# Slot counts of the SBUF working tiles in the feed-forward stages of a two-layer trunk with seven-product block matmuls

A Trainium2 kernel in Tile, reviewed for correctness before it was run.

## The reference

~~~python
import jax, jax.numpy as jnp
from jax import lax
import numpy as np
D_MODEL = 1024
BATCH = 1
SEQ = 1024
DEPTH = 2
CHUNK = 64
POOL_WINDOWS = (2, 4, 8, 16)
POOL_GROUPS = len(POOL_WINDOWS)
D_POOL = D_MODEL // 2
POOL_GW = D_POOL // POOL_GROUPS
D_CONV = D_MODEL // 2
CONV_WIDTH = 31
D_IN_EVEN = D_POOL + 2 * D_CONV
D_MIX_EVEN = D_POOL + D_CONV
SGU_LEN = 2 * CHUNK
SGU_HEADS = 4
D_SGU = D_MODEL
SGU_HD = D_SGU // SGU_HEADS
D_FF = 2816
FFN_CONV_WIDTH = 3
N_EVEN = (DEPTH + 1) // 2
N_ODD = DEPTH // 2
EPS = 1e-6
kernel_name = "pool_conformer_sgu_convffn_hybrid"
def rms_norm(x, g):
    xf = x.astype(jnp.float32)
    y = xf * lax.rsqrt(jnp.mean(xf * xf, axis=-1, keepdims=True) + EPS)
    return (y * g.astype(jnp.float32)).astype(x.dtype)
def layer_norm(x, g, b):
    xf = x.astype(jnp.float32)
    mu = jnp.mean(xf, axis=-1, keepdims=True)
    xc = xf - mu
    var = jnp.mean(xc * xc, axis=-1, keepdims=True)
    y = xc * lax.rsqrt(var + EPS) * g.astype(jnp.float32) + b.astype(jnp.float32)
    return y.astype(x.dtype)
def causal_dwconv(x, w, b):
    k, c = w.shape
    y = lax.conv_general_dilated(
        x, w.astype(x.dtype)[:, None, :], window_strides=(1,), padding=[(k - 1, 0)],
        dimension_numbers=("NWC", "WIO", "NWC"), feature_group_count=c)
    return y + b.astype(x.dtype)
def multiscale_pool_residual(u):
    s = u.shape[1]
    uf = u.astype(jnp.float32)
    cs = jnp.pad(jnp.cumsum(uf, axis=1), ((0, 0), (1, 0), (0, 0), (0, 0)))
    pos = jnp.arange(s)
    outs = []
    for g, w in enumerate(POOL_WINDOWS):
        c = cs[:, :, g]
        lower = jnp.pad(c, ((0, 0), (w - 1, 0), (0, 0)))[:, :s]
        cnt = jnp.minimum(pos + 1, w).astype(jnp.float32)[None, :, None]
        outs.append((c[:, 1:] - lower) / cnt)
    pooled = jnp.stack(outs, axis=2)
    return (pooled - uf).astype(u.dtype)
def pool_conv_mixer(h, w_in, pool_w, pool_scale, conv_w, conv_b, cn_g, cn_b, w_out):
    bsz, s, _ = h.shape
    z = h @ w_in
    za = z[..., :D_POOL]
    zb_val = z[..., D_POOL:D_POOL + D_CONV]
    zb_gate = z[..., D_POOL + D_CONV:]
    pa = multiscale_pool_residual(za.reshape(bsz, s, POOL_GROUPS, POOL_GW))
    ya = jnp.einsum("bsgc,gcd->bsgd", pa, pool_w).reshape(bsz, s, D_POOL) * pool_scale
    gl = zb_val * jax.nn.sigmoid(zb_gate)
    yb = jax.nn.silu(layer_norm(causal_dwconv(gl, conv_w, conv_b), cn_g, cn_b))
    return jnp.concatenate([ya, yb], axis=-1) @ w_out
def sgu_mixer(h, w_in, vn_g, vn_b, w_s, b_s, w_out):
    bsz, s, _ = h.shape
    z = jax.nn.gelu(h @ w_in, approximate=False)
    u, v = jnp.split(z, 2, axis=-1)
    v = layer_norm(v, vn_g, vn_b)
    n = s // SGU_LEN
    v = v.reshape(bsz, n, SGU_LEN, SGU_HEADS, SGU_HD)
    mask = jnp.tril(jnp.ones((SGU_LEN, SGU_LEN), dtype=bool))
    ws = jnp.where(mask[None], w_s, jnp.zeros_like(w_s)).astype(v.dtype)
    sv = jnp.einsum("hqp,bnphd->bnqhd", ws, v) + b_s.T.astype(v.dtype)[None, None, :, :, None]
    return (u * sv.reshape(bsz, s, D_SGU)) @ w_out
def conv_ffn(h, w_up, conv_w, conv_b, w_down):
    z = causal_dwconv(h @ w_up, conv_w, conv_b)
    a, g = jnp.split(z, 2, axis=-1)
    return (jax.nn.silu(g) * a) @ w_down
def setup_inputs(seed: int = 0) -> dict:
    key = jax.random.key(seed)
    ks = iter(jax.random.split(key, 32))
    def nrm(shape, scale):
        return jax.random.normal(next(ks), shape, jnp.float32) * scale
    def gain(shape):
        return 1.0 + nrm(shape, 0.02)
    return {
        "x": nrm((BATCH, SEQ, D_MODEL), 1.0),
        "ev_w_in": nrm((N_EVEN, D_MODEL, D_IN_EVEN), D_MODEL ** -0.5),
        "ev_pool_w": nrm((N_EVEN, POOL_GROUPS, POOL_GW, POOL_GW), POOL_GW ** -0.5),
        "ev_pool_scale": gain((N_EVEN, D_POOL)),
        "ev_conv_w": nrm((N_EVEN, CONV_WIDTH, D_CONV), CONV_WIDTH ** -0.5),
        "ev_conv_b": nrm((N_EVEN, D_CONV), 0.02),
        "ev_cn_g": gain((N_EVEN, D_CONV)),
        "ev_cn_b": nrm((N_EVEN, D_CONV), 0.02),
        "ev_w_out": nrm((N_EVEN, D_MIX_EVEN, D_MODEL), D_MIX_EVEN ** -0.5),
        "od_w_in": nrm((N_ODD, D_MODEL, 2 * D_SGU), D_MODEL ** -0.5),
        "od_vn_g": gain((N_ODD, D_SGU)),
        "od_vn_b": nrm((N_ODD, D_SGU), 0.02),
        "od_w_s": nrm((N_ODD, SGU_HEADS, SGU_LEN, SGU_LEN), SGU_LEN ** -0.5),
        "od_b_s": nrm((N_ODD, SGU_HEADS, SGU_LEN), 0.02),
        "od_w_out": nrm((N_ODD, D_SGU, D_MODEL), D_SGU ** -0.5),
        "ffn_w_up": nrm((DEPTH, D_MODEL, 2 * D_FF), D_MODEL ** -0.5),
        "ffn_conv_w": nrm((DEPTH, FFN_CONV_WIDTH, 2 * D_FF), FFN_CONV_WIDTH ** -0.5),
        "ffn_conv_b": nrm((DEPTH, 2 * D_FF), 0.02),
        "ffn_w_down": nrm((DEPTH, D_FF, D_MODEL), D_FF ** -0.5),
        "mix_norm_g": gain((DEPTH, D_MODEL)),
        "ffn_norm_g": gain((DEPTH, D_MODEL)),
        "final_norm_g": gain((D_MODEL,)),
    }
def reference(x, ev_w_in, ev_pool_w, ev_pool_scale, ev_conv_w, ev_conv_b, ev_cn_g, ev_cn_b,
              ev_w_out, od_w_in, od_vn_g, od_vn_b, od_w_s, od_b_s, od_w_out,
              ffn_w_up, ffn_conv_w, ffn_conv_b, ffn_w_down,
              mix_norm_g, ffn_norm_g, final_norm_g):
    for l in range(DEPTH):
        h = rms_norm(x, mix_norm_g[l])
        i = l // 2
        if l % 2 == 0:
            x = x + pool_conv_mixer(h, ev_w_in[i], ev_pool_w[i], ev_pool_scale[i],
                                    ev_conv_w[i], ev_conv_b[i], ev_cn_g[i], ev_cn_b[i],
                                    ev_w_out[i])
        else:
            x = x + sgu_mixer(h, od_w_in[i], od_vn_g[i], od_vn_b[i], od_w_s[i], od_b_s[i],
                              od_w_out[i])
        x = x + conv_ffn(rms_norm(x, ffn_norm_g[l]), ffn_w_up[l], ffn_conv_w[l],
                         ffn_conv_b[l], ffn_w_down[l])
    return rms_norm(x, final_norm_g)
_first_inputs = setup_inputs
def setup_inputs(seed=0):
    import zlib
    import numpy as np
    out = dict(_first_inputs(seed))
    spreads = {}
    factors = {'ev_pool_scale': 4.755,
     'ev_conv_b': 3.378,
     'ev_cn_g': 5.334,
     'ev_cn_b': 6.501,
     'od_vn_g': 8.0,
     'od_vn_b': 8.0,
     'od_b_s': 5.919,
     'ffn_conv_b': 3.22,
     'mix_norm_g': 3.075,
     'ffn_norm_g': 3.156,
     'final_norm_g': 2.753}
    for name, (base, spread) in spreads.items():
        noise = np.random.default_rng([zlib.crc32(name.encode()), seed]).standard_normal(out[name].shape)
        drawn = base * np.exp(spread * noise) if base else spread * noise
        out[name] = __import__('jax').numpy.asarray(drawn.astype(out[name].dtype))
    for name, factor in factors.items():
        out[name] = (out[name] * factor).astype(out[name].dtype)
    return out
_drawn_inputs = setup_inputs
def setup_inputs(seed=0):
    import zlib
    import numpy as np
    out = dict(_drawn_inputs(seed))
    spreads = {}
    factors = {'ev_cn_g': 16.396,
     'ev_cn_b': 14.254,
     'od_vn_g': 42.027,
     'od_vn_b': 41.798,
     'od_b_s': 31.504,
     'final_norm_g': 20.642,
     'ev_pool_scale': 3.537,
     'ffn_conv_b': 3.458,
     'ffn_norm_g': 3.464}
    for name, (base, spread) in spreads.items():
        noise = np.random.default_rng([zlib.crc32(name.encode()), seed]).standard_normal(out[name].shape)
        drawn = base * np.exp(spread * noise) if base else spread * noise
        out[name] = __import__('jax').numpy.asarray(drawn.astype(out[name].dtype))
    for name, factor in factors.items():
        out[name] = (out[name] * factor).astype(out[name].dtype)
    return out
~~~

## The kernel before

This version deadlocked:

~~~text
DeadlockException: Deadlock detected!
Tile r_u0_1_1_2475 (needed by I-2476, InstDMACopy from kernel.py::377) is waiting for a slot of tag 'raw' of pool 'ffn0' (bufs=3); all of that tag's slots are held by r_u0_0_0_2320, r_u0_0_1_2473, r_u0_1_0_2322.
If the tiles on a line above must be live at the same time, raise bufs= for their tag or give some of them another tag.
  line 863, in kernel: with tile.TileContext(nc, schedule_with_timeline_sim=True) as tc:
~~~

~~~python
from contextlib import ExitStack, contextmanager, nullcontext
import numpy as np
import concourse.bass as bass
import concourse.tile as tile
from concourse import mybir
from concourse._compat import with_exitstack
from concourse.masks import make_identity
F32 = mybir.dt.float32
F32R = mybir.dt.float32r
BF16 = mybir.dt.bfloat16
AF = mybir.ActivationFunctionType
ALU = mybir.AluOpType
PSUM = bass.MemoryType.PSUM
P = 128
D = 1024
S = 1024
HS = S // 2
KT = D // P
DP = 512
WINDOWS = (2, 4, 8, 16)
CW = 31
DFF = 2816
NF = DFF // P
NB = 2
PAD = 32
NSIDE = (9, 6, 8, 12)
LEAD = 6
LN0 = (36, 10, 4)
LN1 = (8, 10, 5)
WARM = 9
N0LAG = (20, 33)
NORM_LAG = ((8, 10), (6, 3), (7, 2), (0, 0))
EPS = 1e-6
COLS = {}
_n = 0
for _name, _w in (
    ("mix_g", 2 * KT),
    ("ffn_g", 2 * KT),
    ("fin_g", KT),
    ("pool_scale", 4),
    ("conv_w", 4 * CW),
    ("conv_b", 4),
    ("cn_g", 4),
    ("cn_b", 4),
    ("vn_g", KT),
    ("vn_b", KT),
    ("fconv_w", 2 * 3 * 2 * NF),
    ("fconv_b", 2 * 2 * NF),
):
    COLS[_name] = _n
    _n += _w
NCOLS = _n
@with_exitstack
def trunk_kernel(ctx: ExitStack, tc: tile.TileContext, a: dict, out: bass.AP):
    nc = tc.nc
    xT, cols_d = a["xT"], a["cols"]
    const = ctx.enter_context(tc.tile_pool(name="const", bufs=1))
    xpool = ctx.enter_context(tc.tile_pool(name="xpool", bufs=1))
    actp = ctx.enter_context(tc.tile_pool(name="actp", bufs=28))
    npool = ctx.enter_context(tc.tile_pool(name="npool", bufs=2))
    tiny = ctx.enter_context(tc.tile_pool(name="tiny", bufs=2))
    now = {}
    @contextmanager
    def stage(name, psum):
        with (
            tc.tile_pool(name=name, bufs=1, reuse_waits="tile") as mp,
            tc.tile_pool(name=f"ps_{name}", bufs=psum, space=PSUM, reuse_waits="tile") as pp,
        ):
            now.update(mp=mp, pp=pp)
            yield mp
    def ps(name):
        return now["pp"].tile([P, HS], F32, tag="pp", name=name)
    def ps2(name):
        return [ps(f"{name}_{h}") for h in range(2)]
    def width(h):
        return HS if h < 2 else HS // 2
    def half(h):
        lo = h * HS if h < 2 else HS + (h - 2) * HS // 2
        return slice(lo, lo + width(h))
    pend = []
    def later(n, fn):
        pend.append([n, fn])
    def tick(n=1):
        for p in pend:
            p[0] -= n
        while True:
            due = [p for p in pend if p[0] <= 0]
            if not due:
                return
            pend.remove(due[0])
            due[0][1]()
    zero = const.tile([P, HS], BF16, name="zero")
    nc.vector.memset(zero, 0.0)
    ident = const.tile([P, P], F32, name="ident")
    make_identity(nc, ident)
    ones = const.tile([P, 1], F32, name="ones")
    nc.vector.memset(ones, 1.0)
    mean_c = const.tile([P, 1], F32, name="mean_c")
    nc.vector.memset(mean_c, 1.0 / DP)
    mhalf = const.tile([P, 4], F32, name="mhalf")
    nc.vector.memset(mhalf, -0.5)
    inv_cnt = const.tile([P, 16], F32, name="inv_cnt")
    for t in range(16):
        nc.gpsimd.memset(inv_cnt[:, t : t + 1], 1.0 / (t + 1))
    table = const.tile([P, 1], F32, name="table")
    nc.scalar.activation(table, ones, AF.Sigmoid)
    g0 = const.tile([P, KT], F32, name="g0")
    nc.scalar.dma_start(g0, cols_d[:, COLS["mix_g"] : COLS["mix_g"] + KT])
    cols = const.tile([P, NCOLS], F32, name="cols")
    def col(name, i):
        c = COLS[name] + i
        return cols[:, c : c + 1]
    def split(src, H, L, leng=None):
        made = nc.scalar.copy(H, src)
        (leng or nc.gpsimd).tensor_tensor(L, src, H.bitcast(F32), op=ALU.subtract)
        return made
    def load_split(src_ap, shape, name, leng=None):
        mp = now["mp"]
        raw = mp.tile(shape, F32, tag="wr", name=f"r_{name}", bufs=2)
        nc.sync.dma_start(raw, src_ap)
        H = mp.tile(shape, F32R, tag="wh", name=f"H_{name}", bufs=4)
        L = mp.tile(shape, F32R, tag="wh", name=f"L_{name}", bufs=4)
        split(raw, H, L, leng)
        return H, L
    def wtile(w_d, name, leng=None):
        return load_split(w_d, [P, KT, P], name, leng=leng)
    def mm3(outs, wH, wL, xs, first, last):
        for o, (xH, xL) in zip(outs, xs):
            nc.tensor.matmul(o, wH, xH, start=first, stop=False)
            nc.tensor.matmul(o, wH, xL, start=False, stop=False)
        for o, (xH, xL) in zip(outs, xs):
            nc.tensor.matmul(o, wL, xH, start=False, stop=last)
        tick(sum(o.shape[-1] for o in outs) / HS)
    def gemm_half(o, W, act, h, ks=range(KT)):
        for k in ks:
            mm3([o], W[0][:, k], W[1][:, k], [act[k][h]], k == 0, k == KT - 1)
    def gemm(W, act, name):
        pt = ps2(f"p_{name}")
        for k in range(KT):
            mm3(pt, W[0][:, k], W[1][:, k], act[k], k == 0, k == KT - 1)
        return pt
    def gemm_pair(Ws, act, name):
        pts = [[None, None] for _ in range(2)]
        for h in range(2):
            for i in range(2):
                pts[i][h] = ps(f"p_{name}{i}_{h}")
                gemm_half(pts[i][h], Ws[i], act, h)
        return pts
    def token_sums(st, srcs):
        for tb in range(srcs[0].shape[-1] // P):
            for i, s in enumerate(srcs):
                nc.tensor.matmul(
                    st[:, tb : tb + 1],
                    s[:, tb * P : (tb + 1) * P],
                    ones,
                    start=i == 0,
                    stop=i == len(srcs) - 1,
                )
    def rstd(st, n, scale, name):
        v = tiny.tile([P, n], F32, tag="v", name=f"v_{name}")
        nc.vector.tensor_scalar(v, st[:, :n], scale, EPS, op0=ALU.mult, op1=ALU.add)
        r = tiny.tile([P, n], F32, tag="r", name=f"r_{name}")
        nc.gpsimd.tensor_tensor(r, v, mhalf[:, :n], op=ALU.pow)
        return r
    def bcast(r, name):
        st = ps(f"bc_{name}")
        n = r.shape[-1]
        for tb in range(n):
            nc.tensor.matmul(
                st[:, tb * P : (tb + 1) * P],
                r[:, tb : tb + 1].broadcast_to([P, P]),
                ident,
                start=True,
                stop=True,
            )
        return st[:, : n * P]
    x = [xpool.tile([P, S], F32, name=f"x{k}") for k in range(KT)]
    class Norm:
        def __init__(self, gname, goff, name, pool=npool, tags=("acc", "sq")):
            self.g, self.off, self.name, self.pool, self.tags = gname, goff, name, pool, tags
            self.acc = [{} for _ in range(4)]
        def feed(self, k, h, eng=nc.vector):
            n = f"{self.name}{k}{h}"
            acc = self.acc[h]
            sq = self.pool.tile([P, width(h)], F32, tag=self.tags[eng in acc], name=f"sq_{n}", bufs=2)
            nc.scalar.activation(sq, x[k][:, half(h)], AF.Square)
            if eng in acc:
                eng.tensor_tensor(acc[eng], acc[eng], sq, op=ALU.add)
            else:
                acc[eng] = sq
        def apply(self, h, fn, d0, d1):
            n = f"{self.name}{h}"
            def stats():
                st = ps(f"st_{n}")
                token_sums(st, list(self.acc[h].values()))
                r = rstd(st, width(h) // P, 1.0 / D, n)
                later(d1, lambda: fn(h, bcast(r, n)))
            later(d0, stats)
        def to(self, act):
            def fn(h, rb):
                for k in range(KT):
                    hf = npool.tile([P, HS], F32, tag="hf", name=f"hf_{self.name}{k}{h}", bufs=3)
                    nc.vector.scalar_tensor_tensor(
                        hf, x[k][:, half(h)], col(self.g, self.off + k), rb, op0=ALU.mult, op1=ALU.mult
                    )
                    H, L = act_half(act, k, h)
                    split(hf, H, L, nc.vector if k % 2 == 0 else nc.gpsimd)
            return fn
    def new_act(n):
        return [[None, None] for _ in range(n)]
    def act_half(act, k, h):
        t = actp.tile([P, 2, HS], F32R, tag="act", name=f"act{k}{h}")
        act[k][h] = [t[:, i] for i in range(2)]
        return act[k][h]
    def out_proj(w_d, act, nxt, fin, name, order=range(KT)):
        for h in range(2):
            for m in range(KT):
                W = wtile(w_d[m], f"{name}{m}_{h}")
                o = ps(f"po_{name}{h}{m}")
                for i, k in enumerate(order):
                    mm3([o], W[0][:, k], W[1][:, k], [act[k][h]], i == 0, i == KT - 1)
                nc.vector.tensor_tensor(x[m][:, half(h)], o, x[m][:, half(h)], op=ALU.add)
                nxt.feed(m, h)
            nxt.apply(h, fin, *NORM_LAG[h])
    def new_set():
        return actp.tile([P, 2, HS], F32R, tag="act", name="set")
    def put_set(sets, p, src, leng):
        t = new_set()
        nc.scalar.copy(t[:, 0], src)
        leng.tensor_tensor(t[:, 1], src, t[:, 0].bitcast(F32), op=ALU.subtract)
        sets[p].append((t[:, 0], t[:, 1]))
    BUFS = {"raw": 3, "S": 2, "hl": 6, "z": 4}
    def buf(tag, shape, dtype, name):
        if tag == "m":
            return npool.tile(shape, dtype, tag="hf", name=name, bufs=3)
        return now["mp"].tile(shape, dtype, tag=tag, name=name, bufs=BUFS[tag])
    class Quad:
        def __init__(self, name, load, nk, sets, evict):
            self.name, self.nk, self.sets, self.evict = name, nk, sets, evict
            self.load, self.a, self.sums = load, None, {}
        def operand(self, p):
            if self.a is None:
                self.a = self.load()
            a11, a12, a21, a22 = self.a
            n = self.name
            w = [P, self.nk, P]
            if p in (5, 6) and 1 not in self.sums:
                s = buf("S", [P, 2, self.nk * P], F32, f"S12_{n}")
                s1, s2 = [s[:, i].rearrange("p (k c) -> p k c", c=P) for i in range(2)]
                nc.gpsimd.tensor_tensor(s1, a21, a22, op=ALU.add)
                nc.gpsimd.tensor_tensor(s2, s1, a11, op=ALU.subtract)
                self.sums[1], self.sums[2] = s1, s2
            if p in (7, 3) and 3 not in self.sums:
                s = buf("S", [P, 2, self.nk * P], F32, f"S34_{n}")
                s3, s4 = [s[:, i].rearrange("p (k c) -> p k c", c=P) for i in range(2)]
                nc.gpsimd.tensor_tensor(s3, a11, a21, op=ALU.subtract)
                nc.gpsimd.tensor_tensor(s4, a12, self.sums[2], op=ALU.subtract)
                self.sums[3], self.sums[4] = s3, s4
            src = {1: a11, 2: a12, 4: a22}[p] if p in (1, 2, 4) else self.sums[{5: 1, 6: 2, 7: 3, 3: 4}[p]]
            t = buf("hl", [P, 2, self.nk * P], F32R, f"w{p}_{n}")
            H, L = [t[:, i].rearrange("p (k c) -> p k c", c=P) for i in range(2)]
            nc.scalar.copy(H, src)
            nc.gpsimd.tensor_tensor(L, src, H.bitcast(F32), op=ALU.subtract)
            return H, L
        def product(self, p, o, start):
            H, L = self.operand(p)
            B = self.sets[p]
            for k in range(self.nk):
                xH, xL = B[k]
                first = start and k == 0
                nc.tensor.matmul(o, H[:, k], xH, start=first, stop=False, skip_group_check=True)
                nc.tensor.matmul(o, H[:, k], xL, start=False, stop=False, skip_group_check=True)
                nc.tensor.matmul(o, L[:, k], xH, start=False, stop=k == self.nk - 1, skip_group_check=True)
                tick()
        def step(self, p):
            n = self.name
            if p == 1:
                self.qa = now["pq"].tile([P, HS], F32, tag="qa", name=f"qa_{n}")
                self.product(1, self.qa, True)
                self.qb = now["pq"].tile([P, HS], F32, tag="qb", name=f"qb_{n}")
                if now["primed"] < 2:
                    now["primed"] += 1
                    nc.tensor.matmul(self.qb, zero[:, :P], zero, start=True, stop=True)
                nc.scalar.copy(self.qb, self.qa)
            elif p == 5:
                self.qe = now["pq"].tile([P, HS], F32, tag="qe", name=f"qe_{n}")
                self.product(5, self.qe, True)
                self.s5 = buf("m", [P, HS], F32, f"s5_{n}")
                nc.scalar.copy(self.s5, self.qe)
                self.evict(5, self)
            elif p == 6:
                self.product(6, self.qb, False)
                nc.vector.tensor_tensor(self.qe, self.qb, self.s5, op=ALU.add)
            elif p == 2:
                self.product(2, self.qa, False)
                self.evict(11, self)
            elif p == 7:
                self.product(7, self.qb, False)
                self.evict(22, self)
            elif p == 3:
                self.product(3, self.qe, False)
                self.evict(12, self)
            else:
                self.product(4, self.qb, False)
                self.evict(21, self)
    def run_quads(quads, half_first):
        n = len(quads)
        order, i0 = [(0, 1), (0, 5)], 0
        if half_first:
            order = [(0, 1), (0, 2), (1, 1), (1, 2), (0, 5), (1, 5), (0, 6), (1, 6), (0, 7), (1, 7)]
            order += [(0, 3), (1, 3), (0, 4), (2, 1), (1, 4), (2, 5)]
            i0 = 2
        for i in range(i0, n):
            order += [(i, 6), (i, 2), (i + 1, 1), (i, 7), (i, 3), (i + 1, 5), (i, 4)]
        for i, p in order:
            if i < n:
                yield i, p
                quads[i].step(p)
    def first_sets(nxt, sets):
        def fn(h, rb):
            def norm(k, o):
                nc.vector.scalar_tensor_tensor(
                    o, x[k][:, half(h)], col(nxt.g, nxt.off + k), rb, op0=ALU.mult, op1=ALU.mult
                )
            n = f"{nxt.name}"
            if h == 0:
                for p, lo in ((1, 0), (2, 4)):
                    for k in range(lo, lo + 4):
                        hf = npool.tile([P, HS], F32, tag="hf", name=f"hf_{n}{k}", bufs=3)
                        norm(k, hf)
                        put_set(sets, p, hf, nc.vector if k % 2 == 0 else nc.gpsimd)
                return
            for k in range(4):
                b, t, t34 = [buf("z", [P, 2, HS], F32, f"{i}_{n}{k}") for i in ("b", "t", "t34")]
                norm(k, b[:, 0])
                H, L = [i.bitcast(F32) for i in sets[1][k]]
                nc.vector.tensor_tensor(t[:, 0], b[:, 0], H, op=ALU.subtract)
                nc.vector.tensor_tensor(t[:, 0], t[:, 0], L, op=ALU.subtract)
                put_set(sets, 5, t[:, 0], nc.gpsimd)
                norm(k + 4, b[:, 1])
                nc.vector.tensor_tensor(t[:, 1], b[:, 1], t[:, 0], op=ALU.subtract)
                put_set(sets, 6, t[:, 1], nc.vector)
                nc.vector.tensor_tensor(t34[:, 0], b[:, 1], b[:, 0], op=ALU.subtract)
                put_set(sets, 7, t34[:, 0], nc.vector if k % 2 else nc.gpsimd)
                put_set(sets, 3, b[:, 1], nc.gpsimd)
                H, L = [i.bitcast(F32) for i in sets[2][k]]
                nc.vector.tensor_tensor(t34[:, 1], H, t[:, 1], op=ALU.subtract)
                nc.vector.tensor_tensor(t34[:, 1], t34[:, 1], L, op=ALU.add)
                put_set(sets, 4, t34[:, 1], nc.vector)
        return fn
    def new_sets():
        return {p: [] for p in range(1, 8)}
    NP = NF // 2
    def turns(cap=3, window=4, build=9.0, mm=4.8):
        done, made, free, t, last, todo = [0] * 4, [], [0.0] * NP, 0.0, 0.0, []
        while min(done) < NP:
            m = len([x for x in todo if x[0] == "turn"]) % 4
            while len(made) < NP and len(made) < min(done) + window:
                i = len(made)
                last = max(last, free[i - window] if i >= window else 0.0) + build
                made.append(last)
                todo.append(("build", i))
            lo = done[m]
            hi = min(max(sum(a <= t for a in made), lo + 1), lo + cap, len(made))
            t = max(t, made[hi - 1]) + mm * (hi - lo)
            todo.append(("turn", m, lo, hi))
            done[m] = hi
            for i in range(min(done)):
                free[i] = free[i] or t
        return todo
    def up(layer, sets, hid_d):
        def load(j):
            def fn():
                raws = []
                for part in range(2):
                    r = buf("raw", [P, KT, P], F32, f"r_u{layer}_{part}_{j}")
                    nc.sync.dma_start(r, a["w_up"][layer, part * NF + j])
                    raws.append(r)
                return raws[0][:, :4], raws[0][:, 4:], raws[1][:, :4], raws[1][:, 4:]
            return fn
        def evict(j):
            z, edge = [None, None], [None]
            def taps(part):
                f = part * NF + j
                w = [col("fconv_w", (layer * 3 + i) * 2 * NF + f) for i in range(3)]
                return w, col("fconv_b", layer * 2 * NF + f)
            def main(part, h, src):
                w, b = taps(part)
                if z[part] is None:
                    z[part] = buf("z", [P, 2, HS], F32, f"z{part}_{layer}_{j}")
                o = z[part][:, h]
                nc.scalar.activation(o, src, AF.Identity, bias=b, scale=w[2])
                for s in (1, 2):
                    nc.vector.scalar_tensor_tensor(
                        o[:, s:], src[:, : HS - s], w[2 - s], o[:, s:], op0=ALU.mult, op1=ALU.add
                    )
            def border(part, last):
                w, _ = taps(part)
                o = z[part][:, 1]
                for s in (1, 2):
                    nc.vector.scalar_tensor_tensor(
                        o[:, :s], last[:, 2 - s :], w[2 - s], o[:, :s], op0=ALU.mult, op1=ALU.add
                    )
            def fn(c, q):
                if c == 11:
                    main(0, 0, q.qa)
                    edge[0] = tiny.tile([P, 2], F32, tag="edge", name=f"edge{layer}_{j}", bufs=3)
                    nc.scalar.copy(edge[0], q.qa[:, HS - 2 :])
                elif c == 22:
                    nc.vector.tensor_tensor(q.s5, q.qb, q.s5, op=ALU.add)
                    main(1, 1, q.s5)
                elif c == 12:
                    main(0, 1, q.qe)
                    border(0, edge[0])
                elif c == 21:
                    main(1, 0, q.qb)
                    border(1, q.qb[:, HS - 2 :])
                    for h in range(2):
                        sg = buf("m", [P, HS], F32, f"sg{layer}_{j}{h}")
                        nc.scalar.activation(sg, z[1][:, h], AF.Sigmoid)
                        nc.vector.tensor_tensor(z[1][:, h], z[1][:, h], sg, op=ALU.mult)
                        nc.vector.tensor_tensor(z[0][:, h], z[0][:, h], z[1][:, h], op=ALU.mult)
                    nc.sync.dma_start(hid_d[j], z[0])
            return fn
        quads = [Quad(f"u{layer}_{j}", load(j), 4, sets, evict(j)) for j in range(NF)]
        for _ in run_quads(quads, True):
            pass
    def down(layer, hid_d, nxt):
        made = {}
        def build(i):
            z = []
            for f in (2 * i, 2 * i + 1):
                t = buf("z", [P, 2, HS], F32, f"d{layer}_{f}")
                nc.sync.dma_start(t, hid_d[f])
                z.append(t)
            b11, b12, b21, b22 = z[0][:, 0], z[0][:, 1], z[1][:, 0], z[1][:, 1]
            t12 = buf("z", [P, 2, HS], F32, f"t12d{layer}_{i}")
            s = new_sets()
            put_set(s, 1, b11, nc.vector)
            nc.vector.tensor_tensor(t12[:, 0], b12, b11, op=ALU.subtract)
            put_set(s, 5, t12[:, 0], nc.vector)
            nc.vector.tensor_tensor(t12[:, 1], b22, t12[:, 0], op=ALU.subtract)
            put_set(s, 6, t12[:, 1], nc.vector)
            put_set(s, 2, b21, nc.vector)
            nc.vector.tensor_tensor(b12, b22, b12, op=ALU.subtract)
            put_set(s, 7, b12, nc.vector)
            put_set(s, 3, b22, nc.vector)
            nc.vector.tensor_tensor(b21, b21, t12[:, 1], op=ALU.subtract)
            put_set(s, 4, b21, nc.vector)
            made[i] = s
        def load(m, lo, hi):
            def fn():
                raws = []
                for mm in (2 * m, 2 * m + 1):
                    r = buf("raw", [P, 2 * (hi - lo), P], F32, f"r_d{layer}_{mm}_{lo}")
                    nc.sync.dma_start(r, a["w_down"][layer, mm, :, 2 * lo : 2 * hi])
                    raws.append(r.rearrange("p (k two) c -> p two k c", two=2))
                return raws[0][:, 0], raws[0][:, 1], raws[1][:, 0], raws[1][:, 1]
            return fn
        def evict(m, final):
            def add(mm, h, src, eng=nc.vector):
                xs = x[mm][:, half(h)]
                eng.tensor_tensor(xs, src, xs, op=ALU.add)
            def fn(c, q):
                if c == 5:
                    add(2 * m + 1, 1, q.s5, nc.gpsimd)
                    return
                mm, h, src = {
                    11: (2 * m, 0, q.qa), 22: (2 * m + 1, 1, q.qb), 12: (2 * m, 1, q.qe), 21: (2 * m + 1, 0, q.qb)
                }[c]
                add(mm, h, src)
                if final:
                    nxt.feed(mm, h)
            return fn
        todo = turns()
        quads = []
        when = {}
        for what in todo:
            if what[0] == "build":
                when.setdefault(len(quads), []).append(what[1])
            else:
                _, m, lo, hi = what
                class Sets:
                    def __init__(self, lo, hi):
                        self.lo, self.hi = lo, hi
                    def __getitem__(self, p):
                        return [made[i][p][0] for i in range(self.lo, self.hi)]
                quads.append(
                    Quad(f"d{layer}_{m}_{lo}", load(m, lo, hi), hi - lo, Sets(lo, hi), evict(m, hi == NP))
                )
        for i, p in run_quads(quads, False):
            if p == 1:
                for b in when.get(i, ()):
                    build(b)
    def ffn(layer, sets, nxt, fin):
        hid_d = [tc.dram_tile([P, 2, HS], F32, name=f"hid{layer}_{j}") for j in range(NF)]
        with (
            stage(f"ffn{layer}", 2) as fp,
            tc.tile_pool(name=f"pq{layer}", bufs=2, space=PSUM, reuse_waits="tile") as pq,
        ):
            now.update(pq=pq, primed=0)
            tick(1000)
            up(layer, sets, hid_d)
            down(layer, hid_d, nxt)
            for h in range(2):
                nxt.apply(h, fin, 0, 0)
            tick(1000)
    with stage("mix0", 8) as mp:
        pw = mp.tile([P, 4, P], F32, name="pw")
        gl = [mp.tile([P, PAD + S], F32, name=f"gl{c}") for c in range(4)]
        for c in range(4):
            nc.gpsimd.memset(gl[c][:, :PAD], 0.0)
        y = [[None, None] for _ in range(4)]
        def conv(c, h, acc):
            def src(k):
                o = PAD + h * HS - (CW - 1 - k)
                return gl[c][:, o : o + HS]
            def w(k):
                return col("conv_w", c * CW + k)
            n = f"{c}{h}"
            nc.scalar.activation(acc, src(CW - 1), AF.Identity, bias=col("conv_b", c), scale=w(CW - 1))
            side = None
            for k in range(NSIDE[c]):
                pr = mp.tile([P, HS], F32, tag="pr" if k else "side", name=f"pr{n}_{k}", bufs=2)
                nc.scalar.activation(pr, src(k), AF.Copy, scale=w(k))
                if side is None:
                    side = pr
                else:
                    nc.gpsimd.tensor_tensor(side, side, pr, op=ALU.add)
            for k in range(CW - 2, NSIDE[c] - 1, -1):
                yield nc.vector.scalar_tensor_tensor(acc, src(k), w(k), acc, op0=ALU.mult, op1=ALU.add)
            if h == 0:
                y[c][0] = mp.tile([P, HS], F32, tag="y", name=f"y{c}0", bufs=4)
            else:
                y[c][1] = gl[c][:, PAD + HS :]
            nc.vector.tensor_tensor(y[c][h], acc, side, op=ALU.add)
        def convs(a_, b_, lead=0):
            runs = [conv(*i, ps("pc%d%d" % i)) for i in (a_, b_)]
            for step in range(lead):
                ins = next(runs[0])
            with tc.issue_after(ins.ins) if lead else nullcontext():
                while runs:
                    runs = [r for r in runs if next(r, None) is not None]
        n0 = [Norm("mix_g", 0, "n0"), Norm("mix_g", 0, "n0", mp, ("side", "pr"))]
        h0 = new_act(KT)
        rb = [mp.tile([P, HS], F32, tag="y", name=f"rb{h}", bufs=4) for h in range(2)]
        warm = ps("warm")
        for i in range(WARM):
            nc.tensor.matmul(warm[:, :P], ident, ident, start=True, stop=True)
        first = []
        for h in range(2):
            src = a["ev_in"][4 + 4 * h]
            raw = mp.tile([P, KT, P], F32, tag="wr", name=f"r_first{h}", bufs=2)
            W = [mp.tile([P, KT, P], F32R, tag="wh", name=f"{i}_first{h}", bufs=4) for i in "HL"]
            first.append(W)
            step = 4 if h else 2
            for lo in range(0, KT, step):
                ks = slice(lo, lo + step)
                nc.sync.dma_start(raw[:, ks], src[:, ks])
                last_split = split(raw[:, ks], W[0][:, ks], W[1][:, ks], nc.vector)
                if not h:
                    for k in range(lo, lo + step):
                        nc.sync.dma_start(x[k][:, half(0)], xT[k * P : (k + 1) * P, half(0)])
            if h:
                for k in range(KT):
                    nc.sync.dma_start(x[k][:, half(1)], xT[k * P : (k + 1) * P, half(1)])
        nc.scalar.dma_start(cols, cols_d)
        nc.sync.dma_start(pw, a["pool_w"].rearrange("g c d -> c g d"))
        for h in range(2):
            for k in range(KT):
                xk, g = x[k][:, half(h)], g0[:, k : k + 1]
                H, L = act_half(h0, k, h)
                made = nc.scalar.activation(H, xk, AF.Copy, scale=g)
                nc.vector.scalar_tensor_tensor(L, xk, g, H.bitcast(F32), op0=ALU.mult, op1=ALU.subtract)
        p0 = []
        def have_rb(h, p):
            nc.scalar.copy(rb[h], p)
            if h == 1:
                glu(0, *p0)
        for h in range(2):
            with tc.issue_after((made if h else last_split).ins):
                for k in range(KT):
                    n0[h].feed(k, h, nc.gpsimd if k % 2 and not h else nc.vector)
            n0[h].apply(h, have_rb, N0LAG[h], 3)
        def w_in(f):
            return wtile(a["ev_in"][f], f"win{f}")
        def glu(c, pv, pg):
            for h in range(2):
                g = gl[c][:, PAD + h * HS : PAD + (h + 1) * HS]
                nc.vector.tensor_tensor(g, pg[h], rb[h], op=ALU.mult)
                nc.scalar.activation(g, g, AF.Sigmoid)
                (nc.gpsimd if c else nc.vector).tensor_tensor(g, g, rb[h], op=ALU.mult)
                nc.vector.tensor_tensor(g, pv[h], g, op=ALU.mult)
        def val_gate(c):
            pv, pg = [gemm(w_in(f), h0, f"vg{f}") for f in (4 + c, 8 + c)]
            glu(c, pv, pg)
        ya = [None] * 4
        def pool_group(g, delay):
            w = WINDOWS[g]
            n = HS + 16
            pz = gemm(w_in(g), h0, f"za{g}")
            pa = actp.tile([P, S], F32, tag="act", name=f"pa{g}")
            for h in range(2):
                u = npool.tile([P, n], F32, tag="hf", name=f"u{g}{h}", bufs=3)
                if h == 0:
                    nc.gpsimd.memset(u[:, :16], 0.0)
                else:
                    nc.vector.tensor_tensor(u[:, :16], pz[0][:, HS - 16 :], rb[0][:, HS - 16 :], op=ALU.mult)
                nc.vector.tensor_tensor(u[:, 16:], pz[h], rb[h], op=ALU.mult)
                s, width = u, 1
                while width < w:
                    t = npool.tile([P, n], F32, tag="acc", name=f"s{g}{h}_{width}")
                    lo = 16 - w + 2 * width
                    nc.gpsimd.tensor_tensor(t[:, lo:], s[:, lo:], s[:, lo - width : n - width], op=ALU.add)
                    s, width = t, 2 * width
                lo = 16
                if h == 0:
                    nc.gpsimd.tensor_tensor(s[:, 16 : 16 + w], s[:, 16 : 16 + w], inv_cnt[:, :w], op=ALU.mult)
                    lo += w
                nc.scalar.activation(s[:, lo:], s[:, lo:], AF.Copy, scale=1.0 / w)
                nc.gpsimd.tensor_tensor(pa[:, half(h)], s[:, 16:], u[:, 16:], op=ALU.subtract)
            def mix():
                pt = ps2(f"ppool{g}")
                for h in range(2):
                    nc.tensor.matmul(pt[h], pw[:, g], pa[:, half(h)], start=True, stop=True)
                H, L = [actp.tile([P, S], F32R, tag="act", name=f"ya{i}{g}") for i in "HL"]
                sc = col("pool_scale", g)
                ya[g] = [(H[:, half(h)], L[:, half(h)]) for h in range(2)]
                for p, (H, L) in zip(pt, ya[g]):
                    nc.scalar.activation(H, p, AF.Copy, scale=sc)
                    nc.vector.scalar_tensor_tensor(L, p, sc, H.bitcast(F32), op0=ALU.mult, op1=ALU.subtract)
            later(delay, mix)
        yb = new_act(4)
        def ln(h, d):
            acc = None
            def center():
                nonlocal acc
                mb = ps(f"mb{h}")
                for c in range(4):
                    nc.tensor.matmul(mb, mean_c.broadcast_to([P, P]), y[c][h], start=c == 0, stop=c == 3)
                for c in range(4):
                    nc.vector.tensor_tensor(y[c][h], y[c][h], mb, op=ALU.subtract)
                    if c == 0:
                        acc = npool.tile([P, HS], F32, tag="acc", name=f"lacc{h}")
                        nc.scalar.activation(acc, y[c][h], AF.Square)
                    else:
                        sq = npool.tile([P, HS], F32, tag="sq", name=f"lsq{c}{h}", bufs=2)
                        nc.scalar.activation(sq, y[c][h], AF.Square)
                        nc.vector.tensor_tensor(acc, acc, sq, op=ALU.add)
                later(d[1], var)
            def var():
                st = ps(f"st_ln{h}")
                token_sums(st, [acc])
                r = rstd(st, 4, 1.0 / DP, f"ln{h}")
                later(d[2], lambda: swish(r))
            def swish(r):
                rb = bcast(r, f"ln{h}")
                for c in range(4):
                    yt = y[c][h]
                    b = col("cn_b", c)
                    nc.vector.scalar_tensor_tensor(yt, yt, col("cn_g", c), rb, op0=ALU.mult, op1=ALU.mult)
                    sg = npool.tile([P, HS], F32, tag="hf", name=f"ysg{c}{h}", bufs=3)
                    nc.scalar.activation(sg, yt, AF.Sigmoid, bias=b)
                    nc.vector.scalar_tensor_tensor(yt, yt, b, sg, op0=ALU.add, op1=ALU.mult)
                    H, L = act_half(yb, c, h)
                    split(yt, H, L, nc.vector if c % 2 == 0 else nc.gpsimd)
            later(d[0], center)
        n1 = Norm("ffn_g", 0, "n1")
        h1 = new_sets()
        to_h1 = first_sets(n1, h1)
        def wout(m, ks, name):
            src = a["ev_out"][m : m + 2, :, ks].rearrange("m p k c -> p m k c")
            return load_split(src, [P, 2, 4, P], name)
        def out_ya():
            for m in range(KT):
                if m % 2 == 0:
                    W = wout(m, slice(0, 4), f"evoa{m}")
                pt = ps2(f"poa{m}")
                for k in (3, 2, 1, 0):
                    mm3(pt, W[0][:, m % 2, k], W[1][:, m % 2, k], ya[k], k == 3, k == 0)
                for h in range(2):
                    nc.vector.tensor_tensor(x[m][:, half(h)], pt[h], x[m][:, half(h)], op=ALU.add)
        def out_yb(h):
            for m in range(KT):
                if m % 2 == 0:
                    W = wout(m, slice(4, 8), f"evob{m}{h}")
                o = ps(f"pob{m}{h}")
                for k in range(4):
                    mm3([o], W[0][:, m % 2, k], W[1][:, m % 2, k], [yb[k][h]], k == 0, k == 3)
                nc.vector.tensor_tensor(x[m][:, half(h)], o, x[m][:, half(h)], op=ALU.add)
                n1.feed(m, h)
            n1.apply(h, to_h1, *NORM_LAG[h])
        p0 += gemm_pair(first, h0, "vg0")
        val_gate(1)
        convs((0, 0), (0, 1))
        pool_group(3, 40)
        val_gate(2)
        convs((1, 0), (1, 1))
        pool_group(2, 40)
        convs((2, 0), (2, 1))
        pool_group(1, 40)
        pool_group(0, 31)
        val_gate(3)
        convs((3, 0), (3, 1), LEAD)
        tick(1000)
        ln(0, LN0)
        out_ya()
        ln(1, LN1)
        out_yb(0)
        out_yb(1)
    n2 = Norm("mix_g", KT, "n2")
    h2 = new_act(KT)
    ffn(0, h1, n2, n2.to(h2))
    with stage("mix1", 8) as mp:
        bias = mp.tile([P, KT, P], F32, name="bias")
        ws = mp.tile([P, 4, P], F32, name="ws")
        def spatial_weights():
            bs = mp.tile([P, 4, P], F32, tag="wr", name="bs", bufs=2)
            nc.sync.dma_start(ws, a["wsT"])
            nc.sync.dma_start(bs, a["b_s"].partition_broadcast(P))
            nc.gpsimd.affine_select(
                out=ws, in_=ws, pattern=[[0, 4], [1, P]], compare_op=ALU.is_ge, fill=0.0, base=0,
                channel_multiplier=-1,
            )
            pt = ps("rows")
            nc.tensor.matmul(
                pt, ones.broadcast_to([P, P]), ws.rearrange("p a b -> p (a b)"), start=True, stop=True
            )
            for j in range(KT):
                q = slice(j // 2 * P, (j // 2 + 1) * P)
                nc.vector.scalar_tensor_tensor(
                    bias[:, j], pt[:, q], col("vn_b", j), bs[:, j // 2], op0=ALU.mult, op1=ALU.add
                )
        u = []
        def evict_u(j, pt):
            ut = actp.tile([P, S], F32, tag="act", name=f"ut{j}")
            for h in range(2):
                nc.scalar.activation(ut[:, half(h)], pt[h], AF.Gelu)
            u.append(ut)
        Ws = [wtile(a["od_u"][j], f"odu{j}") for j in range(2)]
        for j, pt in enumerate(gemm_pair(Ws, h2, "odu")):
            evict_u(j, pt)
        later(8, spatial_weights)
        for j in range(2, KT):
            evict_u(j, gemm(wtile(a["od_u"][j], f"odu{j}"), h2, f"odu{j}"))
        v = [[None, None] for _ in range(2)]
        def gate_in(h):
            for ch in range(2):
                pts = [ps(f"pv{h}{ch}_{i}") for i in range(4)]
                for k2 in range(4):
                    src = a["od_in"][k2 * 2 * P : (k2 + 1) * 2 * P, D + ch * HS : D + (ch + 1) * HS]
                    H, L = load_split(src.rearrange("(k p) c -> p k c", p=P), [P, 2, HS], f"wv{h}{ch}{k2}")
                    for kk in range(2):
                        k = 2 * k2 + kk
                        aH, aL = h2[k][h]
                        for n in range(4):
                            o = pts[n]
                            tn = slice(n * P, (n + 1) * P)
                            nc.tensor.matmul(o, aH[:, tn], H[:, kk], start=k == 0, stop=False)
                            nc.tensor.matmul(o, aH[:, tn], L[:, kk], start=False, stop=False)
                            nc.tensor.matmul(o, aL[:, tn], H[:, kk], start=False, stop=k == KT - 1)
                            tick()
                vt = mp.tile([P, 4, HS], F32, tag="v", name=f"v{h}{ch}", bufs=3)
                v[h][ch] = vt
                for n in range(4):
                    nc.scalar.activation(vt[:, n], pts[n], AF.Gelu)
            st = tiny.tile([P, 4, 2, 6], F32, tag="bst", name=f"bst{h}", bufs=1)
            mv = tiny.tile([P, 4, 2], F32, tag="bmv", name=f"bmv{h}", bufs=1)
            for n in range(4):
                for ch in range(2):
                    nc.vector.bn_stats(st[:, n, ch], v[h][ch][:, n])
                nc.vector.bn_aggr(mv[:, n], st[:, n])
            ve = tiny.tile([P, 4], F32, tag="v", name=f"ve{h}")
            nc.vector.tensor_scalar(ve, mv[:, :, 1], 1.0, EPS, op0=ALU.mult, op1=ALU.add)
            vr = tiny.tile([P, 4], F32, tag="r", name=f"vr{h}")
            nc.gpsimd.tensor_tensor(vr, ve, mhalf, op=ALU.pow)
            for ch in range(2):
                for n in range(4):
                    vt = v[h][ch][:, n]
                    nc.vector.tensor_scalar(
                        vt, vt, mv[:, n, 0:1], vr[:, n : n + 1], op0=ALU.subtract, op1=ALU.mult
                    )
        uv = new_act(KT)
        def spatial(h, j):
            pt = ps(f"psv{h}{j}")
            for n in range(4):
                vs = v[h][j // 4][:, n, (j % 4) * P : (j % 4 + 1) * P]
                nc.tensor.matmul(pt[:, n * P : (n + 1) * P], vs, ws[:, j // 2], start=True, stop=True)
            sv = pt.rearrange("p (n q) -> p n q", q=P)
            nc.vector.scalar_tensor_tensor(
                sv, sv, col("vn_g", j), bias[:, j : j + 1].broadcast_to([P, 4, P]), op0=ALU.mult, op1=ALU.add
            )
            ut = u[j][:, half(h)]
            nc.vector.tensor_tensor(ut, pt, ut, op=ALU.mult)
            H, L = act_half(uv, j, h)
            split(ut, H, L, nc.vector if j % 2 == 0 else nc.gpsimd)
        gate_in(0)
        for j in range(KT):
            later(28 + 4 * j, lambda j=j: spatial(0, j))
        gate_in(1)
        tick(1000)
        for j in range(KT):
            later(28 + 4 * j, lambda j=j: spatial(1, j))
        n3 = Norm("ffn_g", KT, "n3")
        h3 = new_sets()
        out_proj(a["od_out"], uv, n3, first_sets(n3, h3), "odo")
    n4 = Norm("fin_g", 0, "n4")
    def final(h, rb):
        def store(k):
            xk = x[k][:, half(h)]
            nc.vector.scalar_tensor_tensor(xk, xk, col("fin_g", k), rb, op0=ALU.mult, op1=ALU.mult)
            nc.sync.dma_start(out[k * P : (k + 1) * P, half(h)], xk)
        for k in range(KT):
            later(0, lambda k=k: store(k))
    ffn(1, h3, n4, final)
    while pend:
        tick(1)
def _tiles(w):
    k, f = w.shape
    return np.ascontiguousarray(w.reshape(k // P, P, f // P, P).transpose(2, 1, 0, 3))
def _columns(v):
    return np.ascontiguousarray(v).reshape(-1, P).T
def kernel(**inputs):
    import concourse.bacc as bacc
    from concourse.bass_utils import run_bass_kernel_spmd
    i = {k: np.asarray(v) for k, v in inputs.items()}
    conv_w = i["ev_conv_w"][0].reshape(CW, 4, P).transpose(1, 0, 2)
    cols = [
        i["mix_norm_g"],
        i["ffn_norm_g"],
        i["final_norm_g"],
        i["ev_pool_scale"],
        conv_w,
        i["ev_conv_b"],
        i["ev_cn_g"],
        i["ev_cn_b"],
        i["od_vn_g"],
        i["od_vn_b"],
        i["ffn_conv_w"],
        i["ffn_conv_b"],
    ]
    arrays = {
        "xT": np.ascontiguousarray(i["x"][0].T),
        "cols": np.ascontiguousarray(np.concatenate([_columns(c) for c in cols], axis=1)),
        "ev_in": _tiles(i["ev_w_in"][0]),
        "pool_w": i["ev_pool_w"][0],
        "ev_out": _tiles(i["ev_w_out"][0]),
        "od_in": i["od_w_in"][0],
        "od_u": _tiles(i["od_w_in"][0][:, :D]),
        "wsT": np.ascontiguousarray(i["od_w_s"][0].transpose(2, 0, 1)),
        "b_s": i["od_b_s"][0],
        "od_out": _tiles(i["od_w_out"][0]),
        "w_up": np.stack([_tiles(w) for w in i["ffn_w_up"]]),
        "w_down": np.stack([_tiles(w) for w in i["ffn_w_down"]]),
    }
    arrays = {k: np.ascontiguousarray(v) for k, v in arrays.items()}
    nc = bacc.Bacc("TRN2", target_bir_lowering=False, num_devices=1, dynamic_dma_scratch_size=1024)
    aps = {
        k: nc.dram_tensor(f"in_{k}", v.shape, mybir.dt.from_np(v.dtype), kind="ExternalInput").ap()
        for k, v in arrays.items()
    }
    out = nc.dram_tensor("outT", (D, S), F32, kind="ExternalOutput").ap()
    with tile.TileContext(nc, schedule_with_timeline_sim=True) as tc:
        with tc.manual_schedule(engines={mybir.EngineType.PE}):
            trunk_kernel(tc, aps, out)
    r = run_bass_kernel_spmd(nc, [{f"in_{k}": v for k, v in arrays.items()}], core_ids=[0])
    return np.ascontiguousarray(r.results[0]["outT"].T)[None]
~~~

## The change

Each feed-forward matmul is done as 2x2 block products with seven multiplications instead of eight. Every operand is split into a high and a low float32r part. The first two weight groups of the up projection are interleaved so that the PE can work on the first token half while the second half is still being normalised. The raw weight tiles of both groups are then live together, two per group, so the pool gives that tag four slots and both groups can be resident.

~~~diff
--- before.py
+++ after.py
@@ -228,9 +228,9 @@
         t = new_set()
         nc.scalar.copy(t[:, 0], src)
         leng.tensor_tensor(t[:, 1], src, t[:, 0].bitcast(F32), op=ALU.subtract)
         sets[p].append((t[:, 0], t[:, 1]))
-    BUFS = {"raw": 3, "S": 2, "hl": 6, "z": 4}
+    BUFS = {"raw": 4, "S": 2, "hl": 6, "z": 4}
     def buf(tag, shape, dtype, name):
         if tag == "m":
             return npool.tile(shape, dtype, tag="hf", name=name, bufs=3)
         return now["mp"].tile(shape, dtype, tag=tag, name=name, bufs=BUFS[tag])
~~~

## The check

The check is the build for the chip, then a run in the instruction-level simulator with its race detector on. The run must end, and the outputs must be finite and agree with the reference within bounds. The ways it can end:

A. it passes
B. a data race: two accesses to the same memory (SBUF, PSUM or DRAM) that nothing orders, a PSUM bank conflict among them
C. a semaphore race: a wait that different increments can meet, or an increment or clear that is not ordered with a wait and can change what the wait sees
D. deadlock or hang: instructions wait on each other for ever, whether the build finds the cycle, the simulator stops, or the run times out
E. NaN or inf turns up in an output or on the way
F. wrong values: finite, but they differ from the reference by more than the check allows
G. a read of memory that was never written or still holds another tile's data, or an access out of bounds
H. the build refuses the kernel: no space, an operand or instruction that the hardware rules do not allow, or a check of the builder such as low-precision accumulation
I. the chip stops the program with an error

## The review, before the run

**SBUF space, bytes per partition (least trust).** The `raw` tag grows by one slot of `[P, KT, P]` F32, which is 4096 B. Five pools are entered on `ctx` and stay open for the whole kernel:
- `const`: `zero` 1024, `ident` 512, `cols` 548 columns (2192, padded to 2208), small tiles 224. About 3968.
- `xpool`: 8 x 4096 = 32768.
- `actp`: `bufs=28` of `[P, 2, HS]` F32R = 114688.
- `npool`: `hf` 3 x 2112 (the `u` tiles have 528 columns), `acc` 2 x 2112, `sq` 2 x 2048 = 14656.
- `tiny`: about 448.

These come to 166528.

The `ffn0` stage adds `raw` 4 x 4096, `S` 2 x 4096, `hl` 6 x 4096 and `z` 4 x 4096, which is 65536. The total is 232064. The Trainium skill's SBUF page gives 224 KiB active per partition on trn2, or 229376. The kernel also keeps a DMA scratch, `dynamic_dma_scratch_size=1024`, which leaves about 228352.

The new layout is over by about 3700 B, and by 2688 B even with no scratch at all. With three slots the total was 227968, which fits with 384 B to spare. That agrees with the earlier version getting as far as a slot deadlock.

Nothing offsets the increase. The down projection's raw tiles are smaller (at most 3072 B), but a tag is sized to its largest tile. The `mix0` pool (59904) is closed before `ffn0` opens, so it does not add. A pool needs its place before any of its tiles can have a slot, so a space refusal should come before any slot deadlock.

**Slots, if space were available.**
- `raw`: `run_quads(..., True)` has quads 0 and 1 live together, which is four tiles. `(0, 4)` comes before `(2, 1)`, so quad 0's pair is released before quad 2 needs one. Four slots cure the reported wait.
- `S`: two slots do not suffice. `(0, 5)` makes `S12_0` and `(1, 5)` makes `S12_1`. At `(0, 7)`, `S34_0` is first written by `s3`. `S12_0` is still read by `tensor_tensor(s4, a12, self.sums[2])`, which follows `s3` and writes the same new tile. `S12_1` likewise waits for `S34_1`. All three are needed at once, so this is a second deadlock behind the space problem.
- `hl`: released in PE program order; six slots suffice.
- `z`: `z0_0`, `z0_1`, `z1_0` and `z1_1` fill four slots. Quad 0's tiles are released by its sigmoid tail and store before `z0_2` needs one. Safe.
- `hf`: `s5_0`, `s5_1` and one sigmoid tile fit three slots.
- `act`: the seven sets of four fill exactly 28 slots once the mixer's tiles are released. Safe.

**PSUM.** `pp` has two banks, and `qa`, `qb` and `qe` have two each, so eight in all. `qb` is seeded by `nc.scalar.copy(self.qb, self.qa)` and then accumulated without `start`. The Trainium skill's PSUM page says ScalarE writes do not change the written-bits. The `primed` zero matmul sets them once for each of the two `qb` slots, and no later `start` touches those banks. `qe` keeps the bits set by product 5 when VectorE rewrites it. Sound.

**Races and semaphores.** Tile accesses are tracked, there are no hand-written waits, and the changed count alters no access. The `hid_d` store and load go through tracked DRAM tiles.

**Shapes and numerics.** The `raw` views for up (`[:, :4]`, `[:, 4:]`) and down (`p two k c`) match `nk`. The seven-product sums recombine correctly: qa+P2, qb+P7 with `s5` added, qe+P3 and qb+P4 give the four blocks. The change does not touch the arithmetic.

Chances: A 3, B 1, C 0, D 11, E 0, F 1, G 1, H 83, I 0.
Forecast: H.

## The result

The version was refused by the build.

~~~text
ValueError: Not enough space for pool "ffn0" with 64 kb per partition, max_allocated=0 in MemoryType.SB. There was 60.21875 kb per partition left
  Pool allocated at kernel.py:66
  line 865, in kernel: trunk_kernel(tc, aps, out)
~~~

## The repair

A later version passed the same check. Against the failing version:

~~~diff
--- before.py
+++ after.py
@@ -229,7 +229,7 @@
         nc.scalar.copy(t[:, 0], src)
         leng.tensor_tensor(t[:, 1], src, t[:, 0].bitcast(F32), op=ALU.subtract)
         sets[p].append((t[:, 0], t[:, 1]))
-    BUFS = {"raw": 4, "S": 2, "hl": 6, "z": 4}
+    BUFS = {"raw": 4, "S": 2, "hl": 6, "z": 3}
     def buf(tag, shape, dtype, name):
         if tag == "m":
             return npool.tile(shape, dtype, tag="hf", name=name, bufs=3)
@@ -237,26 +237,24 @@
     class Quad:
         def __init__(self, name, load, nk, sets, evict):
             self.name, self.nk, self.sets, self.evict = name, nk, sets, evict
-            self.load, self.a, self.sums = load, None, {}
+            self.load, self.a, self.sums = load, None, None
         def operand(self, p):
             if self.a is None:
                 self.a = self.load()
             a11, a12, a21, a22 = self.a
             n = self.name
             w = [P, self.nk, P]
-            if p in (5, 6) and 1 not in self.sums:
-                s = buf("S", [P, 2, self.nk * P], F32, f"S12_{n}")
-                s1, s2 = [s[:, i].rearrange("p (k c) -> p k c", c=P) for i in range(2)]
+            if p == 5:
+                s = buf("S", [P, 2, self.nk * P], F32, f"S_{n}")
+                self.sums = [s[:, i].rearrange("p (k c) -> p k c", c=P) for i in range(2)]
+                s1, s2 = self.sums
                 nc.gpsimd.tensor_tensor(s1, a21, a22, op=ALU.add)
                 nc.gpsimd.tensor_tensor(s2, s1, a11, op=ALU.subtract)
-                self.sums[1], self.sums[2] = s1, s2
-            if p in (7, 3) and 3 not in self.sums:
-                s = buf("S", [P, 2, self.nk * P], F32, f"S34_{n}")
-                s3, s4 = [s[:, i].rearrange("p (k c) -> p k c", c=P) for i in range(2)]
+            if p == 7:
+                s3, s4 = self.sums
                 nc.gpsimd.tensor_tensor(s3, a11, a21, op=ALU.subtract)
-                nc.gpsimd.tensor_tensor(s4, a12, self.sums[2], op=ALU.subtract)
-                self.sums[3], self.sums[4] = s3, s4
-            src = {1: a11, 2: a12, 4: a22}[p] if p in (1, 2, 4) else self.sums[{5: 1, 6: 2, 7: 3, 3: 4}[p]]
+                nc.gpsimd.tensor_tensor(s4, a12, s4, op=ALU.subtract)
+            src = {1: a11, 2: a12, 4: a22}[p] if p in (1, 2, 4) else self.sums[{5: 0, 6: 1, 7: 0, 3: 1}[p]]
             t = buf("hl", [P, 2, self.nk * P], F32R, f"w{p}_{n}")
             H, L = [t[:, i].rearrange("p (k c) -> p k c", c=P) for i in range(2)]
             nc.scalar.copy(H, src)
~~~

## Which parts matter

Each of these was run through the same check:

- only the part of the repair at lines 232 to 232 (from `BUFS = {"raw": 4, "S": 2, "hl": 6, "z": 4}`) of the failing version: deadlocked ("DeadlockException: Deadlock detected! / Tile r_u0_0_2_2706 (needed by I-2707, InstDMACopy from kernel.py::377) is waiting for a slot of tag 'raw' of pool 'ffn0' (bufs=4); all of that tag's slots are held by r_u0_0_0_2320, r_u0_0_1_2473, r_u0_1_0_2322, r_u0_1_1_2475. / Tile S34_u0_0_2590 (needed by I-2591, InstTensorTensor from kernel.py::256) is waiting for a slot of tag 'S' of pool 'ffn0' (bufs=2); all of that tag's slots are held by S12_u0_0_2517, S12_u0_1_2538.")
- only the part of the repair at lines 247 to 259 (from `if p in (5, 6) and 1 not in self.sums:`) of the failing version: was refused by the build, as before
- the repair without its part at lines 232 to 232 (from `BUFS = {"raw": 4, "S": 2, "hl": 6, "z": 4}`) of the failing version: was refused by the build, as before
- the repair without its part at lines 240 to 240 (from `self.load, self.a, self.sums = load, None, {}`) of the failing version: passed the check

## Why

**The fault.** The changed line is `BUFS = {"raw": 4, "S": 2, "hl": 6, "z": 4}`. The four tags live in the `ffn0` stage pool, and their largest tiles take 4096 B per partition each: `raw` is `[P, KT, P]` F32, `z` is `[P, 2, HS]` F32, and `S` and `hl` are `[P, 2, self.nk * P]` with `nk` = 4. Sixteen slots make 65536 B, which is the message's "64 kb per partition". Its "60.21875 kb per partition left" is 61664 B, so the pool is 3872 B too large.

With three `raw` slots the pool was 61440 B. That fits with 224 B over, provided the outer pools are unchanged, and the change does not touch them. This is why the earlier version got past placement and stopped at a slot deadlock instead. Nearly all the rest of the space is held by `const`, `xpool`, `actp`, `npool` and `tiny`, which are entered on `ctx` and stay open. `actp` alone is 28 x 4096 = 114688 B.

**The part that removes the refusal.** Line 232 lowers `z` to three slots and brings the pool back to 61440 B. That is a real cure: the slot for `raw` is paid for out of `z`. Three `z` slots are enough in all three users. The second-half part of `first_sets`, which runs after the stage is entered, holds `b`, `t` and `t34` for each `k`. Each `build` in `down` holds two loaded tiles and `t12`. In `up`, the fourth tile in code order, quad 1's part 1, is first written at `(1, 7)`. The steps `(0, 3)` and `(0, 4)`, which end quad 0's tiles, do not use that tile, and the new `hl` and `hf` tiles that they write take slots which earlier tiles free without it. The passing runs confirm that three suffice.

**The part that removes the next fault.** With line 232 alone the build deadlocks. In code order:
- `S12_u0_0` is written at `(0, 5)` and `S12_u0_1` at `(1, 5)`. They take both `S` slots.
- `S34_u0_0` is first written by `s3` at `(0, 7)`, so it waits for a slot.
- `S12_u0_0` is read last by `nc.gpsimd.tensor_tensor(s4, a12, self.sums[2], op=ALU.subtract)`. That stands after `s3` and writes into `S34_u0_0`, so its release needs the waiter.
- `S12_u0_1` has its last read in the same statement for quad 1, which writes a still later tile of that tag.

The `raw` line of that message follows from this. `r_u0_0_2` is loaded at `(2, 1)`, after `(0, 4)`. Quad 0's raw tiles are still to be read by the blocked subtractions, and quad 1's by its own later ones.

The repair at lines 247 to 259 writes `s3` and `s4` over `s1` and `s2` in one tile per quad. The order 5, 6, 7, 3 makes this legal: products 5 and 6 have taken their operands before product 7 overwrites the sums, and `s4` is an elementwise subtraction in place. Two slots then serve two live quads. This is also a cure. By itself it leaves the refusal as it was, so both parts are needed.

**What does not matter.** Line 240, `{}` against `None`, is not needed: the repair without it passed. `p == 5` assigns the list before any read.

**Not settled.** The split of the space outside `ffn0` is not printed. Hand-counting gives 61824 B left, 160 B more than the tool reports, and nothing shown names those 160 B. Raising `S` to three instead of sharing its tile would add 4096 B, more than the 224 B left after line 232; not run.

## On a chip

No program reaches the chip, since the build refuses the pool. The limit itself is physical: the Trainium skill's page "SBUF — State Buffer" gives 224 KiB of active memory per partition on trn2 and calls the addresses above it an unbacked hole. By the review's count the layout exceeds that even with no DMA scratch reserved.

## The review in hindsight

The review was right. The step that decided it was adding the five pools entered on `ctx` to the stage pool and comparing with the partition: "The new layout is over by about 3700 B". The tool's figures give 3872 B. It also gave the reason that space comes first: "A pool needs its place before any of its tiles can have a slot".

It found the second fault too. "`S`: two slots do not suffice" names the same waiter and holders as the run of line 232 alone.

One small flaw is the remainder: "fits with 384 B to spare" should be 224 B, because some 160 B were not found. The margin was wide enough for the forecast to hold. On `z` it closed four slots as "Safe", which agrees with the passing runs on three, though it left out the tiles that `first_sets` takes from the same tag. It did not ask whether three would do, and that is where the repair found its space.

## What to carry to other kernels

When a slot deadlock is answered by raising `bufs=`, add up every pool open at that moment before trusting the new count; here one 4096 B slot met a margin of 224 B. Then go on past the named tag: a second tag had too few slots, and the tool named it only once a pool with four `raw` slots fitted. Where a new tile is computed from the old one and replaces it, writing in place can save the slot; check that every other reader of the old value comes earlier in code order, and that the writing instruction may overwrite its own input.
